# A change to a kernel

A Trainium2 kernel in raw Bass. Each change is traced through the code before it is run; then its result is given, and at the end why.

## The inputs

From the reference program:

~~~python
D_MODEL = 1024
BATCH = 1
SEQ = 256
DEPTH = 1
MEM_LEN = 256
HD = 64
SB_HEADS = 8
FOX_HEADS = 8
MEM_HEADS = 4
MEM_HD = 128
D_SB = SB_HEADS * HD
D_FOX = FOX_HEADS * HD
D_MEM = MEM_HEADS * MEM_HD
N_BRANCH = 3
D_FF = 4 * D_MODEL
BLOCK_Q = 128
EPS = 1e-6
NEG_INF = -1e30
SPLITS = (D_SB, D_SB, D_SB, D_FOX, D_FOX, D_FOX, FOX_HEADS, D_MEM, N_BRANCH * D_MODEL)
D_IN = sum(SPLITS)
DEPTH_2 = 2
N_A_LAYERS = DEPTH_2 // 2
N_B_LAYERS = DEPTH_2 - N_A_LAYERS
Q_BLOCK = 128
NEG_INF_2 = -1e30
NORM_EPS = 1e-6
NSA_HEADS = 16
NSA_GROUPS = 4
NSA_HPG = NSA_HEADS // NSA_GROUPS
NSA_DH = 64
CMP_BLOCK = 32
CMP_STRIDE = 16
CMP_HIDDEN = 256
SLC_BLOCK = 64
SLC_TOP = 16
WINDOW = 512
FORCE_SCORE = 1e4
NSA_IN_WIDTH = NSA_HEADS * NSA_DH + 6 * NSA_GROUPS * NSA_DH + 3 * NSA_HEADS
MLA_HEADS = 8
QK_NOPE = 128
QK_ROPE = 64
MLA_V = 128
Q_LORA = 384
KV_LORA = 256
ROPE_THETA = 10000.0
FFN_HIDDEN = -(-8 * D_MODEL // (3 * 256)) * 256
_drawn_inputs = setup_inputs
def setup_inputs(seed=0):
    out = dict(first_inputs(seed))
    for name, value in second_inputs(seed + 1).items():
        if name != "x":
            out[name + "_2"] = value
    return out
def setup_inputs(seed=0):
    import zlib
    import numpy as np
    out = dict(_drawn_inputs(seed))
    spreads = {}
    factors = {'g_mix_norm': 4.832,
     'g_mem_norm': 8.0,
     'g_fox_q': 8.0,
     'g_fox_k': 8.0,
     'g_mem_q': 8.0,
     'g_mem_k': 8.0,
     'g_mlp_norm': 2.959,
     'a_attn_norm_2': 7.691,
     'a_q_norm_2': 8.0,
     'a_kcmp_norm_2': 8.0,
     'a_kslc_norm_2': 8.0,
     'a_kwin_norm_2': 8.0,
     'a_cmp_pos_k_2': 8.0,
     'a_cmp_pos_v_2': 8.0,
     'a_cmp_k_b1_2': 8.0,
     'a_cmp_v_b1_2': 38.463,
     'kv_norm_2': 8.0,
     'kv_c_norm_2': 8.0,
     'kv_k_norm_2': 8.0,
     'b_attn_norm_2': 8.0,
     'b_q_a_norm_2': 8.0,
     'b_q_norm_2': 8.0,
     'ffn_norm_2': 4.067}
    for name, (base, spread) in spreads.items():
        noise = np.random.default_rng([zlib.crc32(name.encode()), seed]).standard_normal(out[name].shape)
        drawn = base * np.exp(spread * noise) if base else spread * noise
        out[name] = jnp.asarray(drawn.astype(out[name].dtype))
    for name, factor in factors.items():
        out[name] = (out[name] * factor).astype(out[name].dtype)
    return out
~~~

## The kernel

This version passes the check below. Parts that the changes do not touch are left out, as marked.

~~~python
from contextlib import ExitStack
from itertools import zip_longest
import numpy as np
import concourse.bass as bass
from concourse import mybir
F32 = mybir.dt.float32
F32R = mybir.dt.float32r
BF16 = mybir.dt.bfloat16
ALU = mybir.AluOpType
ACT = mybir.ActivationFunctionType
AX = mybir.AxisListType.X
EPS = 1e-6
NEG = -1e30
T = 256
D = 1024
CH = 2048
R_RAW, R_CUT = 3, 3
# ... lines 18 to 29 left out
def ins(name, *a, **k):
    return lambda e: OPS[name](e, *a, **k)
# ... lines 32 to 44 left out
def plan():
    out, off = [], 0
    for name, kt, widths in GEMMS:
        mine = []
        for b, w in enumerate(widths):
            per = 8 if w <= 256 else 4
# ... lines 51 to 58 left out
def columns():
    at, n = {}, 0
    for name, w in [
# ... lines 62 to 68 stand in the diff
        n += w
    return at, n
# ... lines 71 to 77 stand in the diff
    streams = {n: [] for n in names}
    count = {n: 0 for n in names}
    seen = {n: {} for n in names}
    sems = {n: ctx.enter_context(nc.semaphore("s_" + n)) for n in names}
    def sem(name):
        sems[name] = ctx.enter_context(nc.semaphore("s_" + name))
        return name
    def emit(eng, fn, waits, inc=True):
        for tok in waits:
# ... lines 87 to 89 left out
            if seen[eng].get(s, 0) < v:
                seen[eng][s] = v
                streams[eng].append(lambda e, s=s, v=v: e.wait_ge(sems[s], v))
        if inc:
            count[eng] += 1
            streams[eng].append(lambda e: fn(e).then_inc(sems[eng], 1))
# ... lines 96 to 98 left out
    def pe(fn, *waits, inc=True):
        return emit("pe", fn, waits, inc)
    def act(fn, *waits):
        return emit("act", fn, waits)
    def dve(fn, *waits):
        return emit("dve", fn, waits)
    def pool(fn, *waits):
        return emit("pool", fn, waits)
    def dma(eng, s, out, in_, *waits):
        count[s] = count.get(s, 0) + 16
        emit(eng, lambda e: e.dma_start(out, in_).then_inc(sems[s], 16), waits, inc=False)
        return (s, count[s])
    nt = [0]
    def sb(stack, shape, dt=F32):
        nt[0] += 1
        return stack.enter_context(nc.sbuf_tensor(f"t{nt[0]}", shape, dt))
    def copy(out, in_, *waits, scale=1.0):
        return act(ins("activation", out, in_, ACT.Copy, scale=scale), *waits)
    def tt(out, a, b, op, *waits, on=None):
        return (on or dve)(ins("tensor_tensor", out, a, b, op), *waits)
    def bc(ap, n):
        return ap.unsqueeze(2).to_broadcast([ap.shape[0], ap.shape[1], n])
    def bm(ap, n):
        return ap.unsqueeze(1).to_broadcast([ap.shape[0], n, ap.shape[1]])
    bank = [ctx.enter_context(nc.psum_tensor(f"ps{i}", [128, 512], F32)) for i in range(8)]
    raw = sb(ctx, [128, R_RAW, CH])
    whi = sb(ctx, [128, R_CUT, CH], F32R)
    wlo = sb(ctx, [128, R_CUT, CH], F32R)
    X = sb(ctx, [128, 2, D])
    HT = (sb(ctx, [128, 8, T], F32R), sb(ctx, [128, 8, T], F32R))
    C = sb(ctx, [128, MASK0])
# ... lines 130 to 136 left out
    def cst(name, rows=128):
        a, w = COLS[name]
        return C[0:rows, a:a + w] if a < MASK0 else late[0][0:rows, a - LATE0:a - LATE0 + w]
    late = []
    ident = cst("ident")
    cmaskb, smaskb, cmpmb = maskb[:, 0:128], maskb[:, 128:256], maskb[:, 256:736]
    used = [0]
    def cols(n):
        used[0] += n
        assert used[0] <= 640, used
        return small[:, used[0] - n:used[0]]
    t_id = dma("sp", sem("d_i"), C[:, 0:128], c_d[:, 0:128])
    tx = {}
    for c in range(2):
        for h in range(2):
            cs = slice(c * 512, (c + 1) * 512)
            tx[h, c] = dma("sp", sem(f"d_x{h}{c}"), X[:, h, cs], x_d[0, h * 128:(h + 1) * 128, cs])
    sem("d_m")
    sem("d_g0"), sem("d_g1")
    for i in range(R_RAW):
        sem(f"d_w{i}")
    g_tok = {}
    def gain_load(i, *waits):
        if i <= G_FF1:
            g_tok[i] = dma("pool", f"d_g{i % 2}", gB[:, i % 2, :], g_d[i:i + 1, :].to_broadcast([128, D]), *waits)
    gain_load(0)
    t_half = pool(ins("memset", half_[:], -0.5))
    t_idb = dve(ins("tensor_copy", identb[:], ident), t_id)
    raw_free = [[] for _ in range(R_RAW)]
# ... lines 166 to 171 stand in the diff
            i = st["load"]
            name, b, k, n, w, off = chunks[i]
            src = w_d[off:off + 128 * n * w].rearrange("(p c) -> p c", p=128)
            loaded[i] = dma("sp", f"d_w{i % R_RAW}", raw[:, i % R_RAW, 0:n * w], src, *raw_free[i % R_RAW])
            raw_free[i % R_RAW] = None
            st["load"] += 1
    slot_of = {}
    def cut_next():
# ... lines 180 to 185 stand in the diff
            g = cst(weight_gain[name])
            for j in range(n):
# ... lines 188 to 195 left out
        cutdone[i] = [t1, t2]
# ... lines 197 to 205 left out
    post = []
    def run_post():
        old = post[:]
        post.clear()
        for f in old:
            f()
    bank_free = [[] for _ in range(8)]
    g_turn = [0]
    pending = []
    def put_off(f, n=1, at=None):
        pending.insert(len(pending) if at is None else at, (n, f))
# ... lines 217 to 240 left out
    def gemm(name, A, ready, evac, pairs=((0, 1), (2, 3)), only=None):
# ... lines 242 to 272 left out
    def gemm_t(name, A, ready, evac, only=None):
# ... lines 274 to 311 left out
        _, _, _, n, w, _ = chunks[i]
        s = slot_of[i]
        k0 = tbank()
# ... lines 315 to 322 left out
        cut_free[s] = [t]
        t = copy(tmp, o, t)
        bank_free[k0] = [t]
# ... lines 326 to 331 left out
        for _ in zip_longest(product(name, *a, only=(0,)), product(name, *a, only=(1,))):
# ... lines 333 to 336 left out
        for _ in g:
# ... lines 338 to 342 left out
    def transposes(srcs, waits):
        k = tbank()
        for j, s in enumerate(srcs):
            n = s.shape[1]
            rows = s.shape[0]
            t = pe(ins("transpose", bank[k][0:n, j * 128:j * 128 + rows], s, ident[0:rows, 0:rows]),
                   t_id, *waits, *bank_free[k], inc=j == len(srcs) - 1)
        return k, t
    def tsplit(src, kt, h, dst, k0, *waits, key=None):
        hi, lo = dst
        toks = {}
        for b in range(0, kt, 4):
            n = min(4, kt - b)
            k, t = transposes([src[:, (b + j) * 128:(b + j + 1) * 128] for j in range(n)], waits)
# ... lines 357 to 365 left out
    def rstd(ss, n, a, b, *waits, on=None):
        t = (on or dve)(ins("tensor_scalar", ss, ss, a, b, ALU.mult, ALU.add), *waits)
# ... lines 368 to 372 left out
    def square_sum(src, ss, *waits):
        t = act(ins("activation", sqx[:, 0:src.shape[1]], src, ACT.Square, accum_out=ss), *waits, *sqx_free)
        sqx_free[:] = [t]
        return t
    def row_rstd(p, toks, r=None):
# ... lines 378 to 380 left out
    def stage(src, h, c, gi, dst, toks, *waits):
        cs = slice(c * 512, (c + 1) * 512)
        if gi is None:
            put_off(lambda: toks.update(tsplit(src[:, h, cs], 4, h, dst, 4 * c, *waits)))
            return
        t = tt(tmpa[:, h, cs], src[:, h, cs], gB[:, gi % 2, cs], ALU.mult, g_tok[gi], *waits, *tmp_free[h, c])
        def later():
            toks.update(tsplit(tmpa[:, h, cs], 4, h, dst, 4 * c, t))
            tmp_free[h, c] = [pe_now()]
        put_off(later)
        return t
# ... lines 392 to 411 stand in the diff
            rdy = u["ready"]()
            if u["mask"] is not None:
                m, c0 = u["mask"]
                w = m.shape[1]
# ... lines 416 to 425 stand in the diff
            mx = u["max"]
            t1 = dve(ins("tensor_reduce", mx, v, AX, ALU.max, negate=True), t)
            sc = [1.0] * nh
            if "scale" in u:
                t1 = tt(mx, mx, u["scale"][0], ALU.mult, t1, u["scale"][1])
# ... lines 431 to 442 stand in the diff
                    srcs.append(P[i % np_][:, a * nk + c:a * nk + min(c + 128, nk)])
            k, t = transposes(srcs, [info[i]])
            p_free[i % np_] = [t]
            rows = srcs[0].shape[1]
# ... lines 447 to 451 left out
            bank_free[k] = [t]
# ... lines 453 to 479 stand in the diff
    sbq, sbk = sb(L0, [128, 4, T]), sb(L0, [128, 4, T])
    sbv = sb(L0, [128, 2, 512])
    fxq_, fxk_ = sb(L0, [128, 8, T]), sb(L0, [128, 8, T])
    fxq, fxk = fxq_[0:66, :, :], fxk_[0:66, :, :]
# ... lines 484 to 486 left out
    mqT, mkT = sb(L0, [128, 4, T]), sb(L0, [128, 4, T])
    mv = sb(L0, [128, 2, 512])
    o_sb = (sb(L0, [128, 4, T], F32R), sb(L0, [128, 4, T], F32R))
    M0 = ExitStack()
    stg = sb(M0, [128, 2, 528])
# ... lines 492 to 496 left out
    tc_ = dma("pool", sem("d_c"), C[:, 128:MASK0], c_d[:, 128:MASK0], loaded[1])
    gain_load(1)
    tm = dma("pool", "d_m", memx[:], mem_d.rearrange("o (h p) d -> p (o h) d", p=128))
    t_mask = dma("pool", sem("d_k"), mask_stage, c_d[:, MASK0:LATE0])
# ... lines 501 to 516 left out
    stg_free = [[], []]
# ... lines 518 to 525 left out
        rel = []
        post.append(lambda: rel.append(tt(out, v, bc(ss, hd), ALU.mult, t, *free)))
        return rel
    def pairs_T(src, n, h, dst, tok, scale=None, d0=0):
        k, t = transposes([src[:, j * 128:(j + 1) * 128] for j in range(n)], [tok])
        p = bank[k][:, 0:n * 128].rearrange("p (k t) -> p k t", t=128)
        t1 = copy(dst[:, d0:d0 + n, h * 128:(h + 1) * 128], p, t, scale=1.0 if scale is None else scale)
        bank_free[k] = [t1]
        return t1, t
    def aug_T(src, n, h, dst, tok, g, d0=0):
        out = []
        for b in range(0, n, 4):
            m = min(4, n - b)
            k, t = transposes([src[:, b + j, :] for j in range(m)], tok)
            p = bank[k][0:66, 0:m * 128].rearrange("p (k t) -> p k t", t=128)
            t1 = copy(dst[:, d0 + b:d0 + b + m, h * 128:(h + 1) * 128], p, t, scale=g)
            bank_free[k] = [t1]
            out.append(t1)
        return out, t
    def ev_sbqk(b, h, ps, t):
        src = (fxv, stg)[b]
        t1 = copy(src[:, h, 0:512], ps, t, tok0["r"], scale=r0[:, h:h + 1])
# ... lines 548 to 566 left out
        t1 = act(ins("activation", na, z, ACT.Abs), t0)
        t1 = act(ins("activation", e_, na, ACT.Exp, scale=-1.0), t1)
        t1 = act(ins("activation", l, e_, ACT.Ln, bias=1.0), t1)
        t1 = dve(ins("scalar_tensor_tensor", out=f, in0=z, scalar=0.0, in1=l, op0=ALU.min, op1=ALU.subtract), t1)
# ... lines 571 to 582 left out
        bank_free[k] = [tF]
# ... lines 584 to 594 left out
        a, bb = (1.0, 64 * EPS) if b == 0 else (1.0 / 64, EPS)
        rel = head_norm(ps, 8, 64, a, bb, v[:, :, 0:64], (r0[:, h:h + 1], tok0["r"]), t, *stg_free[h])
        fcol, ocol = (64, 65) if b == 0 else (65, 64)
        src = FT[:, h, 40:48] if b == 0 else FT[:, h, 48:56]
        t1 = pool(ins("tensor_copy", v[:, :, fcol], src), tok0["F"], *stg_free[h])
        t2 = pool(ins("memset", v[:, :, ocol], 1.0), *stg_free[h])
# ... lines 601 to 606 left out
    def g_T(src, n, h, dst, tok, g, d0=0):
        k, t = transposes([src[:, j * 128:(j + 1) * 128] for j in range(n)], [tok])
        p = bank[k][:, 0:n * 128].rearrange("p (k t) -> p k t", t=128)
        t1 = copy(dst[:, d0:d0 + n, h * 128:(h + 1) * 128], p, t, scale=g)
        bank_free[k] = [t1]
# ... lines 612 to 614 left out
        rel = head_norm(ps, 4, 128, 1.0, 128 * EPS, v, (r0[:, h:h + 1], tok0["r"]), t, *stg_free[h])
# ... lines 616 to 625 left out
        rel = head_norm(ps, 4, 128, 1.0 / 128, EPS, v, (rm[:, h:h + 1], t_rm), t, *stg_free[h])
# ... lines 627 to 682 left out
        for _ in g:
# ... lines 684 to 691 left out
        t1 = act(ins("activation", o, ps, ACT.Tanh, scale=rh[:, h:h + 1]), t, tok0["rh"], t_mem_used)
# ... lines 693 to 695 left out
    def tick():
        step()
        next(gate_gen, None)
    o_fx = (sb(L0, [128, 4, T], F32R), sb(L0, [128, 4, T], F32R))
    o_tok = tmpa[:, :, 0:512]
    sb_view = [[x[:, 2 * j:2 * j + 2, :].rearrange("p a t -> p (a t)") for j in range(2)] for x in (sbq, sbk)]
    def finish_into(dst, h, nh, dv, sums, done):
        def f(ob, t):
            r = cols(nh)
            t1 = dve(ins("reciprocal", r, sums), t)
            t2 = tt(dst.rearrange("p (n d) -> p n d", d=dv), ob[:, 0:nh * dv].rearrange("p (n d) -> p n d", d=dv),
                    bc(r, dv), ALU.mult, t1, *o_free[h])
            done(h, t2)
            return [t2]
        return f
    sb_used = pe_now()
    o_free = [[sb_used], [sb_used]]
    units = []
    def done_branch(i):
        def f(h, t):
            def later():
                t_oT[i].update(tsplit(o_tok[:, h, :], 4, h, o_fx if i == 1 else HT, 0, t))
                o_free[h] = tmp_free[h, 0] = tmp_free[h, 1] = [pe_now()]
            if i == 1:
                put_off(later, 2)
            else:
                after_gates.append(later)
        return f
    after_gates = []
    for h in range(2):
# ... lines 726 to 751 stand in the diff
        put_off(f)
# ... lines 753 to 765 left out
        t1 = tt(mtmp[:, h, :], ps, g, ALU.mult, t, tg, t_attn_used, *mt_free[h])
        t2 = t_mg[h, nb] = tt(o, o, mtmp[:, h, :], ALU.add, t1, t_mg[h, nb], on=pool if b % 3 == 1 else dve)
# ... lines 768 to 774 left out
    def residual(name, A, ready, nxt=(), scale=None):
        p, tq, toks = [cols(2), cols(2)], [], [{} for _ in nxt]
        last = [None]
        def ev_res(b, h, ps, t):
# ... lines 779 to 785 left out
            if not nxt:
                t_out.append(dma("sp", sem(f"d_o{h}{b}"), out_d[0, h * 128:(h + 1) * 128, cs], o, t1))
# ... lines 788 to 799 left out
    tc_ = dma("pool", sem("d_l"), late[0][:], c_d[:, LATE0:], nx[1][1])
    def ffn(up, down, kt, swiglu, nx, nxt):
        t_h, (r, t_r) = nx
# ... lines 803 to 852 left out
        F.close()
# ... lines 854 to 878 stand in the diff
    def dup_T(i, h, t1, t2):
        k, tp = transposes([dup[:, i, h, g, :, :].rearrange("p a d -> p (a d)") for g in range(4)], [t1, t2])
        p = bank[k][:, :].rearrange("p (g t) -> p g t", t=128)
        t3 = copy(KD[i][0:64, :, h * 128:(h + 1) * 128], p[0:64], tp)
        if h == 0:
            t4 = dve(ins("tensor_copy", KD[i][64:128, :, 0:127], p[64:128, :, 1:128]), tp)
        else:
# ... lines 886 to 901 stand in the diff
            rel = []
            for i in range(2):
                src = ps[:, i * 256:(i + 1) * 256].rearrange("p (g d) -> p g d", d=64)
                t1 = copy(dup[:, i, h, :, 0, :], src, t, t_r, scale=r[:, h:h + 1])
                t2 = pool(ins("tensor_copy", dup[:, i, h, :, 1, :], dup[:, i, h, :, 0, :]), t1)
                put_off(lambda i=i, t1=t1, t2=t2: dup_T(i, h, t1, t2), 2)
# ... lines 908 to 921 stand in the diff
    def ev_ngate(h, ps, t):
        o = ng[:, h, :]
        t1 = act(ins("activation", o, ps, ACT.Tanh, scale=rh[:, h:h + 1]), t, t_rh)
        t2 = dve(ins("tensor_scalar", o, o, 0.5, 0.5, ALU.mult, ALU.add), t1)
# ... lines 926 to 933 left out
    t_blk = []
    for i, pos in enumerate(("posk", "posv")):
        for g in range(4):
# ... lines 937 to 965 stand in the diff
        t = tt(y, x, x, ALU.mult, t)
# ... lines 967 to 969 left out
        def rest():
            t1 = dve(ins("tensor_scalar", y, y, 0.5, 0.5, ALU.mult, ALU.add), t)
            t1 = tt(y, x, y, ALU.mult, t1)
            def later():
                k, tp = transposes([y[:, 0:128], y[:, 128:256]], [t1])
# ... lines 975 to 982 left out
    def compressed(i):
        w2 = cst("w2k" if i == 0 else "w2v")
        ob = tbank()
# ... lines 986 to 994 left out
        t1 = act(ins("activation", sqx[0:60, 0:64], o, ACT.Square, accum_out=ss), t, *sqx_free)
        sqx_free[:] = [t1]
# ... lines 997 to 1007 stand in the diff
    put_off(lambda: compressed(1), at=1)
# ... lines 1009 to 1012 left out
    units = []
# ... lines 1014 to 1016 left out
    ORDER = (1, 2, 0)
    def fin_nsa(br, h, hg, sums):
        def f(ob, t):
            f8 = cols(8)
            g = ng[:, h, :].rearrange("p (n c) -> p n c", c=3)[:, hg * 8:(hg + 1) * 8, br]
            t1 = dve(ins("reciprocal", f8, sums), t)
            t1 = tt(f8, f8, g, ALU.mult, t1, tn["g", h])
            dst = ot[:, h, hg * 512:(hg + 1) * 512]
            o3 = ob[:, :].rearrange("p (n d) -> p n d", d=64)
            if br == ORDER[0]:
                t_ot[h, hg] = tt(dst.rearrange("p (n d) -> p n d", d=64), o3, bc(f8, 64), ALU.mult, t1)
                return [t_ot[h, hg]]
            tmp = ob_tmp[:, hg, :]
            t2 = tt(tmp.rearrange("p (n d) -> p n d", d=64), o3, bc(f8, 64), ALU.mult, t1, *ob_free[hg])
            t3 = t_ot[h, hg] = tt(dst, dst, tmp, ALU.add, t2, t_ot[h, hg], on=pool if br == ORDER[1] else dve)
            ob_free[hg] = [t3]
            if br == ORDER[2]:
                put_off(lambda: t_w.update(tsplit(dst, 4, h, *((o_lo, 0) if hg == 0 else (HT, 4)), t3, key=4 * hg)), 2)
            return [t2]
# ... lines 1036 to 1071 stand in the diff
    A = ExitStack()
    kpe = sb(A, [128, 2, 64])
    vv = sb(A, [128, 2, D])
    qn, kn = sb(A, [128, 8, T]), sb(A, [128, 8, T])
    low = (sb(A, [128, 5, T], F32R), sb(A, [128, 5, T], F32R))
    b0 = COLS["b1k"][0] - LATE0
    tabs = late[0][:, b0:b0 + 512].rearrange("p (i h j d) -> p i h j d", i=2, h=2, j=4)
    stg = sb(A, [128, 2, D])
    rk = sb(A, [128, 2, 64])
    qr, kr = sb(A, [64, 8, T]), sb(A, [64, 8, T])
    qraw = sb(A, [128, 2, 1536])
    knr = sb(A, [128, 2, D])
    t_h, (r, t_r) = nx
# ... lines 1085 to 1094 left out
    def rope(src, n, i, h, out, waits, on):
# ... lines 1096 to 1098 left out
        t = [tt(p[j], (x1, x2, x1, x2)[j], bm(tabs[:, i, h, j, :], n), ALU.mult, t_tab, *waits, *rt_free, *tmp_all(), on=on)
# ... lines 1100 to 1105 left out
    scl = {}
    ksum, qsum = cols(32), cols(32)
    def low_rank(k0, n, gcol, key):
        def f(b, h, ps, t):
            ss = cols(1)
            w = n * 128
            t1 = act(ins("activation", sqx[:, 0:w], ps[:, 0:w], ACT.Square, scale=r[:, h:h + 1], accum_out=ss), t, t_r,
                     *sqx_free)
            sqx_free[:] = [t1]
            if key == "c":
                ta["kc", h] = act(ins("activation", sqx[:, 256:320], ps[:, 256:320], ACT.Square, scale=r[:, h:h + 1],
                                      accum_out=ksum[:, h * 8:h * 8 + 1]), t, t_r, *sqx_free)
                sqx_free[:] = [ta["kc", h]]
                t1 = ta["kpe", h] = copy(kpe[:, h, :], ps[:, 256:320], t, t_r, scale=r[:, h:h + 1])
            c = tmpa[:, h, 512:512 + w] if key == "c" else tmpa[:, h, 0:w]
            t2 = tt(c, ps[:, 0:w], cst(gcol), ALU.mult, t1, tc_, *tmp_all())
            t3 = rstd(ss, 1, 1.0 / w, EPS, t1, on=pool)
            scl[key, h] = ss, tt(ss, ss, r[:, h:h + 1], ALU.mult, t3, on=pool)
            def later():
                ta.setdefault(key, {}).update(tsplit(c, n, h, low, k0, t2, key=0))
                tmp_free[h, key == "c"] = [pe_now()]
            put_off(later, 1 if key == "c" else 2)
            return [t1, t2]
# ... lines 1129 to 1148 left out
        kc, kn_ = ksum[:, h * 8:h * 8 + 1], ksum[:, 16 + h * 8:24 + h * 8]
# ... lines 1150 to 1153 left out
        t5 = tt(r3, rk[:, h, :].unsqueeze(1).to_broadcast([128, 8, 64]), bc(kn_, 64), ALU.mult, *ta["rk", h], t, *ro_free[h],
                *tmp_all(), on=pool)
# ... lines 1156 to 1167 left out
        dst = knr if b < 2 else vv
        s, t_s = scl["c", h]
        t1 = ta["kv", b, h] = copy(dst[:, h, (b % 2) * 512:(b % 2 + 1) * 512], ps, t, t_s, scale=s)
# ... lines 1171 to 1183 left out
        t1 = copy(o, ps, t, t_s, scale=s)
# ... lines 1185 to 1204 left out
    units = []
    t_w = {}
    om = stg
    def fin_mla(h, c, sums):
        def f(ob, t):
            f4 = cols(4)
            t1 = dve(ins("reciprocal", f4, sums), t)
            o = om[:, h, c * 512:(c + 1) * 512]
            t2 = tt(o.rearrange("p (n d) -> p n d", d=128), ob[:, :].rearrange("p (n d) -> p n d", d=128), bc(f4, 128),
                    ALU.mult, t1, *s_free[h])
            put_off(lambda: t_w.update(tsplit(o, 4, h, *((low, 0) if c == 0 else (HT, 4)), t2, key=4 * c)), 2)
            return [t2]
        return f
    def rdy_mla(h, c):
        return lambda: [*tq[h, c], *[t for a in range(h + 1) for t in tk[a, c]]]
    def vr_mla(h, c):
        return lambda: [ta["kv", 2 + c, a] for a in range(h + 1)]
    for c in range(2):
        for h in range(2):
# ... lines 1224 to 1241 stand in the diff
        for c in range(2):
            tmp_free[h, c] = [pe_now(), *rt_free]
# ... lines 1244 to 1246 left out
    for s, v in t_out:
        streams["sp"].append(lambda e, s=s, v=v: e.wait_ge(sems[s], v))
    with nc.Block() as block:
        @block.tensor
        def _(e):
# ... lines 1252 to 1254 left out
        def _(e):
# ... lines 1256 to 1275 left out
    br = [i["w_branch_sb"][0], i["w_branch_fox"][0], i["w_branch_mem"][0]]
# ... lines 1277 to 1296 left out
def constants(i):
    f = np.float32
    c = np.zeros((128, NCOL), f)
    def put(name, v):
        a, w = COLS[name]
        v = np.asarray(v, f)
        c[:v.shape[0], a:a + w] = v.reshape(v.shape[0], w)
# ... lines 1304 to 1312 left out
    j = np.arange(60) % 15
    own = (np.arange(60) // 15)[None, :] == np.arange(4)[:, None]
# ... lines 1315 to 1326 stand in the diff
    put("sin", np.sin(ang))
# ... lines 1328 to 1337 stand in the diff
    put_in("gqq", i["b_q_norm_2"][0, 0:128].reshape(128, 1))
    put_in("grk", np.broadcast_to(i["kv_k_norm_2"][128:192], (128, 64)))
# ... lines 1340 to 1347 left out
    put_in("w2v", i["a_cmp_v_w2_2"][0].reshape(2, 128, 64).transpose(1, 0, 2).reshape(128, 128))
    put_in("bf", np.broadcast_to(i["b_forget"][0], (128, 8)))
# ... lines 1350 to 1355 stand in the diff
    i = {n: np.asarray(v) for n, v in inputs.items()}
    chunks, total = plan()
# ... lines 1358 to 1365 left out
    for name, b, k, n, width, off in chunks:
        m = w[name][k * 128:(k + n) * 128, first[name, b]:first[name, b] + width]
        stream[off:off + 128 * n * width] = m.reshape(n, 128, width).transpose(1, 0, 2).ravel()
# ... lines 1369 to 1375 stand in the diff
    build(nc, *args, out)
    r = run_bass_kernel_spmd(nc, [{f"in_{n}": a for n, a in arrays.items()}], core_ids=[0])
    return r.results[0]["out_0"]
~~~

## The check

Each version is built for the chip and then run in the instruction-level simulator with its race detector on. The run must end, and the outputs must be finite and agree with the reference within bounds. A version can fail by a data race, a semaphore race, a deadlock, NaN or inf, wrong values, a read of memory that it has not written, or a refusal by the build. The simulator fills memory that was never written with NaN and refuses most reads of bytes that still belong to an earlier tile.

## Change 1, to the kernel above

~~~diff
--- before.py
+++ after.py
@@ -62,7 +62,7 @@
             ("ident", 128), ("negl", 128), ("negone", 128), ("upper", 128), ("one", 128), ("gfq", 1), ("gfk", 1),
             ("gmq", 1), ("gmk", 1), ("bf", 8),
             ("cmask", 128), ("smask", 128), ("cmpm", 480),
-            ("rowv", 2), ("qaug", 64), ("kaug", 4), ("caug", 2), ("cos", 64), ("sin", 64), ("gnq", 1), ("gnc", 1),
+            ("rowv", 2), ("cos", 64), ("sin", 64), ("gnq", 1), ("gnc", 1),
             ("gns", 1), ("gnw", 1), ("gkk", 1), ("gqq", 1), ("posk", 16), ("posv", 16), ("b1k", 256), ("b1v", 256), ("gkv", 8), ("gmla", 8),
             ("w2k", 128), ("w2v", 128), ("grk", 64), ("grq", 64), ("gkc", 256), ("gqa", 384)]:
         at[name] = (n, w)
@@ -71,7 +71,7 @@
 COLS, NCOL = columns()
 MASK0, LATE0 = COLS["cmask"][0], COLS["rowv"][0]
 G_MIX, G_MEM, G_MLP, G_NSA, G_FF0, G_FF1 = range(6)
-def build(nc, x_d, mem_d, w_d, c_d, g_d, out_d):
+def build(nc, x_d, mem_d, w_d, c_d, g_d, p_d, out_d):
     chunks, _ = plan()
     ctx = ExitStack()
     names = ["pe", "act", "dve", "pool", "sp"]
@@ -166,6 +166,7 @@
     cut_free = [[] for _ in range(R_CUT)]
     loaded, cutdone = {}, {}
     st = {"load": 0, "cut": 0}
+    plain = {"cmpk", "cmpv"}
     weight_gain = {"kva": "gkv", "qa": "gmla"}
     def fill():
         while st["load"] < len(chunks) and raw_free[st["load"] % R_RAW] is not None:
@@ -180,6 +181,8 @@
         i = st["cut"]
         name, b, k, n, w, off = chunks[i]
         st["cut"] += 1
+        if name in plain:
+            return
         s = slot_of[i] = i % R_CUT
         r, h, l = raw[:, i % R_RAW, 0:n * w], whi[:, s, 0:n * w], wlo[:, s, 0:n * w]
         if name in weight_gain:
@@ -392,20 +395,20 @@
     def pe_now():
         return ("pe", count["pe"])
     def attention(store, units, free, s_banks=(6, 7), o_banks=(2, 3), lag=1, tick=step):
-        run_post()
         P, PT = store
         np_, nt_, ns_ = len(P), len(PT), len(s_banks)
         p_free, pt_free = [free] * np_, [free] * nt_
         n = len(units)
         groups = []
         for u in units:
-            if u["group"] not in groups:
-                groups.append(u["group"])
+            for hd in u["heads"]:
+                if hd["group"] not in groups:
+                    groups.append(hd["group"])
         info = {}
         def stage_a(i):
             u = units[i]
             k = s_banks[i % ns_]
-            nk = u["heads"][0]["keys"]
+            nk = u["keys"]
             nh = len(u["heads"])
             v = bank[k][:, 0:nh * nk].rearrange("p (a k) -> p a k", k=nk)
             first = True
@@ -416,10 +419,12 @@
                 pe(ins("matmul", v[:, :, c0:c0 + w], identb[:], bm(m, nh), start=True, stop=False, skip_group_check=True),
                    t_idb, t_mask, *rdy, *bank_free[k], inc=False)
                 first = False
-            for a, hd in enumerate(u["heads"]):
-                o = bank[k][:, a * nk:(a + 1) * nk]
-                for z, (l, r) in enumerate(hd["products"]):
-                    end = z == len(hd["products"]) - 1 and a == nh - 1
+            for a, (c0, w, prods) in enumerate(u["products"]):
+                for z, (l, r) in enumerate(prods):
+                    o = bank[k][:, c0:c0 + w]
+                    if len(r.shape) == 3:
+                        o = o.rearrange("p (a k) -> p a k", a=r.shape[1])
+                    end = z == len(prods) - 1 and a == len(u["products"]) - 1
                     t = pe(ins("matmul", o, l, r, start=first, stop=end, skip_group_check=True),
                            *rdy, *bank_free[k], inc=end)
                     first = False
@@ -431,12 +436,12 @@
                 sc = [u["scale"][0][:, a:a + 1] for a in range(nh)]
             for a in range(nh):
                 t = act(ins("activation", P[i % np_][:, a * nk:(a + 1) * nk], bank[k][:, a * nk:(a + 1) * nk], ACT.Exp,
-                            bias=mx[:, a:a + 1], scale=sc[a], accum_out=u["sum"][:, a:a + 1]), t1, *p_free[i % np_])
+                            bias=mx[:, a:a + 1], scale=sc[a], accum_out=u["sum"][a]), t1, *p_free[i % np_])
             bank_free[k] = [t]
             info[i] = t
         def stage_b(i):
             u = units[i]
-            nk = u["heads"][0]["keys"]
+            nk = u["keys"]
             srcs = []
             for a in range(len(u["heads"])):
                 for c in range(0, nk, 128):
@@ -453,27 +458,34 @@
             info[i] = t
         def stage_c(i):
             u = units[i]
-            ob = o_banks[groups.index(u["group"]) % len(o_banks)]
             z = 0
             vrdy = u["vready"]()
             for hd in u["heads"]:
                 vs = hd["values"]
+                ob = o_banks[groups.index(hd["group"]) % len(o_banks)]
                 for c, (rows, v) in enumerate(vs):
-                    t = pe(ins("matmul", bank[ob][:, hd['o']:hd['o'] + v.shape[1]], PT[i % nt_][0:rows, z * 128:(z + 1) * 128], v, start=c == 0, stop=c == len(vs) - 1),
-                        info[i], *vrdy, *bank_free[ob],
-                        inc=hd is u["heads"][-1] and c == len(vs) - 1)
+                    t = pe(ins("matmul", bank[ob][:, hd['o']:hd['o'] + v.shape[1]],
+                               PT[i % nt_][0:rows, z * 128:(z + 1) * 128], v, start=c == 0, stop=c == len(vs) - 1),
+                           info[i], *vrdy, *bank_free[ob], inc=hd is u["heads"][-1] and c == len(vs) - 1)
                     z += 1
             pt_free[i % nt_] = [t]
-            if u["last"] is not None:
-                bank_free[ob] = u["last"](bank[ob], t)
+            for g, f in u["last"].items():
+                ob = o_banks[groups.index(g) % len(o_banks)]
+                bank_free[ob] = f(bank[ob], t)
         for i in range(n + lag + 1):
-            if i < n:
+            early = i < n and units[i].get("before") is not None
+            if early:
+                units[i]["before"]()
+            elif i < n:
                 stage_a(i)
             if 0 <= i - lag < n:
                 stage_b(i - lag)
             if 0 <= i - lag - 1 < n:
                 stage_c(i - lag - 1)
-            tick()
+            if early:
+                stage_a(i)
+            if i > 0:
+                tick()
         pending[:] = [(1, f) for _, f in pending]
     L0 = ExitStack()
     FT = sb(L0, [128, 2, 64])
@@ -726,26 +738,29 @@
         nkb, per = h + 1, 4 // (h + 1)
         sums = cols(8)
         for u0 in range(0, 8, per):
-            hs = []
+            hs, pr = [], []
             for n in range(u0, u0 + per):
-                hs.append(dict(products=[(fxq[:, n, h * 128:(h + 1) * 128], fxk[:, n, 0:128 * nkb])],
-                               keys=128 * nkb,
+                pr.append(((n - u0) * 128 * nkb, 128 * nkb, [(fxq[:, n, h * 128:(h + 1) * 128], fxk[:, n, 0:128 * nkb])]))
+                hs.append(dict(group=("fox", h),
                                values=[(128, fxv[:, b, n * 64:(n + 1) * 64]) for b in range(nkb)], o=n * 64))
-            units.append(dict(heads=hs, mask=(cmaskb, 128 * h), group=("fox", h), max=cols(per), sum=sums[:, u0:u0 + per],
+            units.append(dict(products=pr, heads=hs, keys=128 * nkb, mask=(cmaskb, 128 * h), max=cols(per),
+                              sum=[sums[:, n:n + 1] for n in range(u0, u0 + per)],
                               ready=lambda: [t for b in range(2) for g in range(2) for t in tok0["fx", b, g]],
                               vready=lambda: [tok0["fxv", 0], tok0["fxv", 1]],
-                              last=finish_into(o_tok[:, h, :], h, 8, 64, sums, done_branch(1))
-                              if u0 + per == 8 else None))
+                              last={("fox", h): finish_into(o_tok[:, h, :], h, 8, 64, sums, done_branch(1))}
+                              if u0 + per == 8 else {}))
     for h in range(2):
         sums = cols(4)
         for u0 in range(0, 4, 2):
-            hs = [dict(products=[(mqT[:, n, h * 128:(h + 1) * 128], mkT[:, n, :])], keys=256,
-                       values=[(128, mv[:, b, n * 128:(n + 1) * 128]) for b in range(2)], o=n * 128)
-                  for n in range(u0, u0 + 2)]
-            units.append(dict(heads=hs, mask=None, group=("mem", h), max=cols(2), sum=sums[:, u0:u0 + 2],
+            two = range(u0, u0 + 2)
+            pr = [((n - u0) * 256, 256, [(mqT[:, n, h * 128:(h + 1) * 128], mkT[:, n, :])]) for n in two]
+            hs = [dict(values=[(128, mv[:, b, n * 128:(n + 1) * 128]) for b in range(2)], o=n * 128, group=("mem", h))
+                  for n in two]
+            units.append(dict(products=pr, heads=hs, keys=256, mask=None, max=cols(2), sum=[sums[:, n:n + 1] for n in two],
                               ready=lambda: [tok0["mq", 0], tok0["mq", 1], tok0["mk", 0], tok0["mk", 1]],
                               vready=lambda: [tok0["mv", 0], tok0["mv", 1]],
-                              last=finish_into(o_tok[:, h, :], h, 4, 128, sums, done_branch(2)) if u0 == 2 else None))
+                              last={("mem", h): finish_into(o_tok[:, h, :], h, 4, 128, sums, done_branch(2))}
+                              if u0 == 2 else {}))
     attention(sb_view, units, [sb_used], tick=tick)
     run(gate_gen)
     for f in after_gates:
@@ -854,25 +869,27 @@
         return nx
     nx = ffn("up", "down", 32, False, nx, (G_NSA,))
     N = ExitStack()
-    nq = sb(N, [66, 16, T])
-    ks, kw = sb(N, [66, 4, T]), sb(N, [66, 4, T])
+    qA, qB = sb(N, [128, 8, T], F32R), sb(N, [72, 8, T], F32R)
+    kA, kB = sb(N, [128, 4, 2, T], F32R), sb(N, [72, 4, 2, T], F32R)
+    cA, cB = sb(N, [128, 60], F32R), sb(N, [72, 2, 60], F32R)
     vs_, vw = sb(N, [128, 2, 256]), sb(N, [128, 2, 256])
-    kcT = sb(N, [66, 60])
     vc = sb(N, [60, 64])
-    kst = sb(N, [60, 66])
+    kst = sb(N, [60, 128])
     ng = sb(N, [128, 2, 48])
-    stg = sb(N, [128, 2, 528])
+    stg = sb(N, [128, 2, 1024])
     hid = [sb(N, [128, 2, 60]) for _ in range(2)]
     N2 = ExitStack()
     KD = [sb(N2, [128, 4, T]) for _ in range(2)]
-    blk = sb(N2, [128, 16, 60])
-    blks = [(sb(N2, [128, 16, 60], F32R), sb(N2, [128, 16, 60], F32R)) for _ in range(2)]
+    blk = [sb(N2, [128, 16, 60]) for _ in range(2)]
     dup = sb(N2, [128, 2, 2, 4, 2, 64])
     gx, gy = sb(N2, [60, 2, 256]), sb(N2, [60, 2, 256])
     ngt = sb(N2, [48, T])
     t_h, (r, t_r) = nx
     rh = cols(2)
     t_rh = pool(ins("tensor_scalar", rh, r, 0.5, None, ALU.mult), t_r)
+    t_pos = [dma("pool", sem(f"d_p{i}"), dst[64:72].rearrange(f), p_d[:, a:b].bitcast(F32R), t_r)
+             for i, (dst, f, a, b) in enumerate(((qB, "p n t -> p (n t)", 0, 2048), (kB, "p g b t -> p (g b t)", 2048, 4096),
+                                                 (cB, "p g k -> p (g k)", 4096, 4216)))]
     tn = {}
     stg_free = [[], []]
     kd_tok = [[], []]
@@ -886,16 +903,32 @@
             t4 = dve(ins("tensor_copy", KD[i][64:128, :, 127:255], p[64:128, :, :]), tp)
         bank_free[k] = [t3, t4]
         kd_tok[i] += [t3, t4]
+    def stack_T(v, h, A, B, g, low, waits):
+        toks = []
+        for b in range(0, v.shape[1], 4):
+            k, t = transposes([v[:, b + j, :] for j in range(4)], waits)
+            p = bank[k][:, :].rearrange("p (n t) -> p n t", t=128)
+            a, bb = (x[:, b:b + 4, h * 128:(h + 1) * 128] for x in (A, B))
+            t1 = copy(a, p, t, scale=g)
+            t2 = pool(ins("tensor_copy", bb[0:64], a[0:64].bitcast(F32)), t1)
+            t3 = dve(ins("scalar_tensor_tensor", out=a[low], in0=p[low], scalar=g[low], in1=a[low].bitcast(F32),
+                         op0=ALU.mult, op1=ALU.subtract), t1, t2)
+            bank_free[k] = [t1, t3]
+            toks += [t2, t3]
+        return toks, t
+    LOW_Q, LOW_K = slice(64, 128), slice(0, 64)
     def ev_q(b, h, ps, t):
-        v = stg[:, h, :].rearrange("p (n d) -> p n d", d=66)
+        v = stg[:, h, :].rearrange("p (n d) -> p n d", d=128)
         rel = head_norm(ps, 8, 64, 1.0, 64 * EPS, v[:, :, 0:64], (r[:, h:h + 1], t_r), t, *stg_free[h])
-        a = h * 32 + b * 16
-        t1 = pool(ins("tensor_copy", v[:, :, 64:66], cst("qaug")[:, a:a + 16].rearrange('p (n c) -> p n c', c=2)),
-                  tc_, *stg_free[h])
+        both = []
+        post.append(lambda: both.append(pool(ins("tensor_copy", v[:, :, 64:128], v[:, :, 0:64]), *rel)))
         def later():
-            tn["q", b, h], tp = aug_T(v, 8, h, nq, [*rel, t1], cst("gnq", 66), d0=b * 8)
+            tn["q", b, h], tp = stack_T(v, h, qA, qB, cst("gnq"), LOW_Q, [*rel, *both])
             stg_free[h] = [tp]
-        put_off(later, 2)
+        if b == 0:
+            put_off(later, 2)
+        else:
+            tn["later", h] = later
         return rel
     def ev_nsa(b, h, ps, t):
         if b == 0:
@@ -908,14 +941,16 @@
                 rel = [t1]
             return rel
         else:
-            dst, dv, g = ((ks, vs_, "gns"), (kw, vw, "gnw"))[b - 1]
-            v = stg[:, h, 0:264].rearrange("p (n d) -> p n d", d=66)
+            br = b - 1
+            dv, g = ((vs_, "gns"), (vw, "gnw"))[br]
+            v = stg[:, h, 0:512].rearrange("p (n d) -> p n d", d=128)
             tn["v", b, h] = copy(dv[:, h, :], ps[:, 256:512], t, t_r, scale=r[:, h:h + 1])
             rel = head_norm(ps[:, 0:256], 4, 64, 1.0 / 64, EPS, v[:, :, 0:64], (r[:, h:h + 1], t_r), t, tn["v", b, h],
-                           *stg_free[h])
-            t1 = pool(ins("tensor_copy", v[:, :, 64:66], bm(cst("kaug")[:, h * 2:h * 2 + 2], 4)), tc_, *stg_free[h])
+                            *stg_free[h])
+            both = []
+            post.append(lambda: both.append(pool(ins("tensor_copy", v[:, :, 64:128], v[:, :, 0:64]), *rel)))
             def later():
-                tn["k", b, h], tp = aug_T(v, 4, h, dst, [*rel, t1], cst(g, 66))
+                tn["k", b, h], tp = stack_T(v, h, kA[:, :, br, :], kB[:, :, br, :], cst(g), LOW_K, [*rel, *both])
                 stg_free[h] = [tp]
             put_off(later, 2)
             return rel
@@ -937,29 +972,24 @@
             v = KD[i][:, g, :].rearrange("p (j k c) -> p j k c", k=8, c=2)
             for a in range(2):
                 src = v[:, a:a + 15, :, 0].rearrange("p j k -> p k j")
-                dst = blk[:, a * 8:(a + 1) * 8, g * 15:(g + 1) * 15]
+                dst = blk[i][:, a * 8:(a + 1) * 8, g * 15:(g + 1) * 15]
                 pos_ = cst(pos)[:, a * 8:(a + 1) * 8]
-                t = tt(dst, src, bc(pos_, 15), ALU.add, *kd_tok[i], tc_, *(t_blk[0] if i else []))
-        t1 = copy(blks[i][0][:], blk[:], t)
-        t_blk.append([t1, tt(blks[i][1][:], blk[:], blks[i][0][:].bitcast(F32), ALU.subtract, t1)])
+                t = tt(dst, src, bc(pos_, 15), ALU.add, *kd_tok[i], tc_)
+        t_blk.append(t)
     thin("ngate", op_h, t_h, ngt[:], ev_ngate)
     run(gemm("nsq0", op_h, t_h, lambda b, h, ps, t: ev_q(0, h, ps, t)))
     def mlp(i, name, b1):
         o = bank[6 + i][0:60, 0:256]
-        hi, lo = blks[i]
         for c in [c for c in range(len(chunks)) if chunks[c][0] == name]:
             assert used_chunks[0] == c
             used_chunks[0] += 1
             prepare(c)
-            s, k0 = slot_of[c], chunks[c][2]
+            k0 = chunks[c][2]
             for j in range(8):
-                k = k0 + j
-                wh, wl = whi[:, s, j * 256:(j + 1) * 256], wlo[:, s, j * 256:(j + 1) * 256]
-                pe(ins("matmul", o, hi[:, k, :], wh, start=k == 0, stop=False), *t_blk[i], *cutdone[c], *bank_free[6 + i],
-                   inc=False)
-                pe(ins("matmul", o, hi[:, k, :], wl, start=False, stop=False), inc=False)
-                t = pe(ins("matmul", o, lo[:, k, :], wh, start=False, stop=k == 15), inc=j == 7)
-            cut_free[s] = [t]
+                t = pe(ins("matmul", o, blk[i][:, k0 + j, :], raw[:, c % R_RAW, j * 256:(j + 1) * 256],
+                           start=k0 + j == 0, stop=k0 + j == 15), t_blk[i], loaded[c], *bank_free[6 + i], inc=j == 7)
+            raw_free[c % R_RAW] = [t]
+            fill()
         x, y = gx[:, i, :], gy[:, i, :]
         t = tt(x, o, cst(b1, 60), ALU.add, t, tc_)
         bank_free[6 + i] = [t]
@@ -997,11 +1027,18 @@
         t1 = rstd(ss, 1, 1.0 / 64, EPS, t1)
         t1 = dve(ins("tensor_scalar", kst[:, 0:64], o, ss, None, ALU.mult), t1)
         bank_free[ob] = [t1]
-        t2 = pool(ins("tensor_copy", kst[:, 64:66], cst('caug', 60)), tc_)
+        t2 = pool(ins("tensor_copy", kst[:, 64:128], kst[:, 0:64]), t1)
         def later():
             k, t3 = transposes([kst[:]], [t1, t2])
-            tn["kc"] = copy(kcT[:], bank[k][0:66, 0:60], t3, scale=cst("gnc", 66))
-            bank_free[k] = [tn["kc"]]
+            p = bank[k][:, 0:60]
+            t4 = copy(cA[:], p, t3, scale=cst("gnc"))
+            tn["kc"] = []
+            for g in range(2):
+                tn["kc"].append(pool(ins("tensor_copy", cB[0:64, g, :], cA[0:64].bitcast(F32)), t4))
+            t5 = dve(ins("scalar_tensor_tensor", out=cA[LOW_K], in0=p[LOW_K], scalar=cst("gnc")[LOW_K],
+                         in1=cA[LOW_K].bitcast(F32), op0=ALU.mult, op1=ALU.subtract), t4, *tn["kc"])
+            tn["kc"].append(t5)
+            bank_free[k] = [t4, t5]
         put_off(later, at=1)
     run(gemm("nsq1", op_h, t_h, lambda b, h, ps, t: ev_q(1, h, ps, t)))
     put_off(lambda: compressed(0), at=0)
@@ -1036,36 +1073,45 @@
         return f
     def rdy_nsa(br, h, hg):
         def f():
-            if br == 0:
-                return [*tn["q", hg, h], tn["kc"]]
-            return [*tn["q", hg, h], *[t for a in range(h + 1) for t in tn["k", br, a]]]
+            k = tn["kc"] if br == 0 else [t for a in range(h + 1) for b in (1, 2) for t in tn["k", b, a]]
+            return [*tn["q", hg, h], *k, *t_pos]
         return f
     def vr_nsa(br, h):
-        return lambda: [tn["vc"]] if br == 0 else [tn["v", br, a] for a in range(h + 1)]
+        return lambda: [tn["vc"]] if br == 0 else [tn["v", b, a] for b in (1, 2) for a in range(h + 1)]
+    def later_queries():
+        for h in range(2):
+            tn["later", h]()
     for hg in range(2):
         for h in range(2):
-            for br in ORDER:
-                sums = cols(8)
-                nkb = 1 if br == 0 else h + 1
-                per = 4 // nkb
-                for u0 in range(0, 8, per):
-                    hs = []
-                    for n in range(hg * 8 + u0, hg * 8 + u0 + per):
-                        q = nq[:, n, h * 128:(h + 1) * 128]
-                        g = n // 4
-                        o = (n % 8) * 64
-                        if br == 0:
-                            hs.append(dict(products=[(q, kcT[:])], keys=60, values=[(60, vc[:])], o=o))
-                        else:
-                            kk, vv = ((ks, vs_), (kw, vw))[br - 1]
-                            hs.append(dict(products=[(q, kk[:, g, 0:128 * nkb])], keys=128 * nkb,
-                                           values=[(128, vv[:, b, g * 64:(g + 1) * 64]) for b in range(nkb)], o=o))
-                    mask = (cmpmb[:, (h * 4 + g) * 60:(h * 4 + g + 1) * 60], 0) if br == 0 else (cmaskb, 128 * h)
-                    units.append(dict(heads=hs, mask=mask, group=("nsa", h, br, hg), max=cols(per),
-                                      sum=sums[:, u0:u0 + per], ready=rdy_nsa(br, h, hg), vready=vr_nsa(br, h),
-                                      last=fin_nsa(br, h, hg, sums) if u0 + per == 8 else None))
+            sums = [cols(8) for _ in range(3)]
+            nkb = h + 1
+            hs_ = slice(h * 128, (h + 1) * 128)
+            per = 2 // nkb
+            for u0 in range(0, 8, per):
+                ns = range(u0, u0 + per)
+                w = 256 * nkb
+                pr, hs = [], []
+                for n in ns:
+                    g = (hg * 8 + n) // 4
+                    ks_ = slice(0, 128 * nkb)
+                    pr.append(((n - u0) * w, w, [(qA[:, n, hs_], kA[:, g, :, ks_]), (qB[:, n, hs_], kB[:, g, :, ks_])]))
+                    for br, dv in ((1, vs_), (2, vw)):
+                        hs.append(dict(values=[(128, dv[:, b, g * 64:(g + 1) * 64]) for b in range(nkb)], o=n * 64,
+                                       group=(hg, h, br)))
+                units.append(dict(products=pr, heads=hs, keys=128 * nkb, mask=(cmaskb, 128 * h), max=cols(len(hs)),
+                                  sum=[sums[br][:, n:n + 1] for n in ns for br in (1, 2)], ready=rdy_nsa(1, h, hg),
+                                  vready=vr_nsa(1, h), before=later_queries if (hg, h, u0) == (1, 0, 0) else None,
+                                  last={(hg, h, br): fin_nsa(br, h, hg, sums[br]) for br in (1, 2)} if u0 + per == 8 else {}))
+            for u0 in range(0, 8, 4):
+                ns = range(u0, u0 + 4)
+                pr = [((n - u0) * 60, 60, [(qA[:, n, hs_], cA[:]), (qB[:, n, hs_], cB[:, hg, :])]) for n in ns]
+                hs = [dict(values=[(60, vc[:])], o=n * 64, group=(hg, h, 0)) for n in ns]
+                g = h * 4 + hg * 2 + u0 // 4
+                units.append(dict(products=pr, heads=hs, keys=60, mask=(cmpmb[:, g * 60:(g + 1) * 60], 0), max=cols(4),
+                                  sum=[sums[0][:, n:n + 1] for n in ns], ready=rdy_nsa(0, h, hg), vready=vr_nsa(0, h),
+                                  last={(hg, h, 0): fin_nsa(0, h, hg, sums[0])} if u0 == 4 else {}))
     attention([[sb(N, [128, 512]) for _ in range(3)], [sb(N, [128, 512]) for _ in range(2)]], units, [],
-              s_banks=(6, 7, 0), lag=2)
+              s_banks=(6, 7, 0), o_banks=(2, 3, 1), lag=2)
     nx = residual("nwo", parts(o_lo, range(4)) + parts(HT, range(4, 8)), t_w, (G_FF0,))
     N.close()
     nx = ffn("gu0", "dn0", 22, True, nx, (None,))
@@ -1224,18 +1270,18 @@
             nkb, per = h + 1, 4 // (h + 1)
             sums = cols(4)
             for u0 in range(0, 4, per):
-                hs = []
-                for n in range(c * 4 + u0, c * 4 + u0 + per):
-                    hs.append(dict(products=[(qn[:, n, h * 128:(h + 1) * 128], kn[:, n, 0:128 * nkb]),
-                                             (qr[:, n, h * 128:(h + 1) * 128], kr[:, n, 0:128 * nkb])],
-                                   keys=128 * nkb,
-                                   values=[(128, vv[:, b, n * 128:(n + 1) * 128]) for b in range(nkb)],
-                                   o=(n % 4) * 128))
-                n0 = c * 4 + u0
-                units.append(dict(heads=hs, mask=(cmaskb, 128 * h), group=("mla", h, c), max=cols(per),
-                                  scale=(scl["q", h][0][:, n0:n0 + per], scl["q", h][1]),
-                                  sum=sums[:, u0:u0 + per], ready=rdy_mla(h, c), vready=vr_mla(h, c),
-                                  last=fin_mla(h, c, sums) if u0 + per == 4 else None))
+                hs, pr = [], []
+                ns = range(c * 4 + u0, c * 4 + u0 + per)
+                for n in ns:
+                    pr.append(((n - ns[0]) * 128 * nkb, 128 * nkb,
+                               [(qn[:, n, h * 128:(h + 1) * 128], kn[:, n, 0:128 * nkb]),
+                                (qr[:, n, h * 128:(h + 1) * 128], kr[:, n, 0:128 * nkb])]))
+                    hs.append(dict(values=[(128, vv[:, b, n * 128:(n + 1) * 128]) for b in range(nkb)],
+                                   o=(n % 4) * 128, group=("mla", h, c)))
+                units.append(dict(products=pr, heads=hs, keys=128 * nkb, mask=(cmaskb, 128 * h), max=cols(per),
+                                  scale=(scl["q", h][0][:, ns[0]:ns[0] + per], scl["q", h][1]),
+                                  sum=[sums[:, n % 4:n % 4 + 1] for n in ns], ready=rdy_mla(h, c), vready=vr_mla(h, c),
+                                  last={("mla", h, c): fin_mla(h, c, sums)} if u0 + per == 4 else {}))
     attention([[knr[:, 0, 0:512], knr[:, 0, 512:1024], knr[:, 1, 0:512]], [qraw[:, 0, 0:512], qraw[:, 1, 0:512]]],
               units, [], s_banks=(6, 7, 0), lag=2)
     for h in range(2):
@@ -1315,12 +1361,6 @@
     ok = own[None, None] & (16 * j[None, None, None, :] + 31 <= t[:, :, None, None])
     put("cmpm", np.where(ok, 0.0, NEG).reshape(128, 480))
     put("rowv", t >= 31)
-    sl = (f(2.0) ** (f(-8.0) * np.arange(1, 17, dtype=f) / f(16))).astype(f)
-    q = np.stack([np.broadcast_to(-sl * t[:, :, None].astype(f), (128, 2, 16)),
-                  np.broadcast_to(sl, (128, 2, 16))], -1)
-    put("qaug", q)
-    put("kaug", np.stack([np.ones((128, 2)), t], -1))
-    put("caug", np.stack([np.ones(60), 16 * j + 15.5], -1))
     inv = (f(10000.0) ** (-np.arange(0, 64, 2, dtype=f) / f(64))).astype(f)
     ang = t[:, :, None].astype(f) * inv
     put("cos", np.cos(ang))
@@ -1328,10 +1368,11 @@
     def put_in(name, v):
         a, w = COLS[name]
         c[:v.shape[0], a:a + w] = v
-    for name, key in (("gfq", "g_fox_q"), ("gfk", "g_fox_k"), ("gnq", "a_q_norm_2"), ("gnc", "a_kcmp_norm_2"),
-                      ("gns", "a_kslc_norm_2"), ("gnw", "a_kwin_norm_2")):
+    for name, key in (("gfq", "g_fox_q"), ("gfk", "g_fox_k")):
         put_in(name, i[key].reshape(64, 1))
         c[64:66, COLS[name][0]] = 1.0
+    for name, key in (("gnq", "a_q_norm_2"), ("gnc", "a_kcmp_norm_2"), ("gns", "a_kslc_norm_2"), ("gnw", "a_kwin_norm_2")):
+        put_in(name, np.concatenate([i[key].reshape(64, 1)] * 2))
     put_in("gmq", i["g_mem_q"].reshape(128, 1))
     put_in("gmk", i["g_mem_k"].reshape(128, 1))
     put_in("gkk", i["kv_k_norm_2"][0:128].reshape(128, 1))
@@ -1350,6 +1391,27 @@
     put_in("gkc", np.broadcast_to(i["kv_c_norm_2"], (128, 256)))
     put_in("gqa", np.broadcast_to(i["b_q_a_norm_2"][0], (128, 384)))
     return c
+def position_rows():
+    f = np.float32
+    def high(x):
+        return ((x.view(np.uint32) + 0x800) & np.uint32(0xFFFFF000)).view(f)
+    sl = (f(2.0) ** (f(-8.0) * np.arange(1, 17, dtype=f) / f(16))).astype(f)
+    t = np.arange(T, dtype=f)
+    q = np.zeros((2, 4, 8, T), f)
+    q[:, 0] = (-sl[:, None] * t).reshape(2, 8, T)
+    q[:, 2] = np.broadcast_to(sl[:, None], (16, T)).reshape(2, 8, T)
+    for a in (0, 2):
+        x = q[:, a].copy()
+        q[:, a] = high(x)
+        q[:, a + 1] = x - q[:, a]
+    k = np.zeros((2, 4, 4, 2, T), f)
+    c = np.zeros((2, 4, 2, 60), f)
+    for hg in range(2):
+        k[hg, 0:2, 2 * hg:2 * hg + 2] = 1.0
+        k[hg, 2:4, 2 * hg:2 * hg + 2] = t
+        c[hg, 0:2, hg] = 1.0
+        c[hg, 2:4, hg] = 16 * (np.arange(60) % 15) + 15.5
+    return np.concatenate([x.reshape(8, -1) for x in (q, k, c)], 1)
 def kernel(**inputs):
     import concourse.bacc as bacc
     from concourse.bass_utils import run_bass_kernel_spmd
@@ -1369,7 +1431,7 @@
     gains = np.stack([i["g_mix_norm"][0], i["g_mem_norm"][0], i["g_mlp_norm"][0], i["a_attn_norm_2"][0],
                       i["ffn_norm_2"][0], i["ffn_norm_2"][1]])
     arrays = {"x": np.ascontiguousarray(i["x"]), "mem": np.ascontiguousarray(i["mem"]), "w": stream,
-              "c": constants(i), "g": gains}
+              "c": constants(i), "g": gains, "p": position_rows()}
     nc = bacc.Bacc("TRN2", target_bir_lowering=False, num_devices=1)
     args = [nc.dram_tensor(f"in_{n}", a.shape, F32, kind="ExternalInput").ap() for n, a in arrays.items()]
     out = nc.dram_tensor("out_0", (1, T, D), F32, kind="ExternalOutput").ap()
~~~

### Trace

1. Hunks, in order.
- Columns: `qaug`, `kaug`, `caug` leave the late constant area.
- `build` gains `p_d`.
- `plain = {"cmpk", "cmpv"}`: those chunks skip the cut and stay in `raw`.
- `attention`: the opening `run_post()` goes, `groups` is built per head, products and heads are separated, `last` becomes a dict, `before` is added, and the tick at i = 0 goes.
- Fox and mem units are reshaped.
- NSA tensors: `qA,qB,kA,kB,cA,cB`, a wider `stg`, two `blk`. Position DMAs use new semaphores `d_p0..2`.
- `stack_T` replaces `aug_T` in `ev_q` and `ev_nsa`.
- `mlp` reads `blk` and `raw` directly.
- `compressed` fills `cA`, `cB`.
- NSA units use o_banks (2,3,1).
- MLA units are reshaped.
- Constants: doubled gains and `position_rows`.

2. Columns. `qaug` 64 + `kaug` 4 + `caug` 2 = 70 columns fewer. Both `columns()` and `constants` drop them, and no printed user remains. `p` has 2048 + 2048 + 120 = 4216 columns, matching the slices 0:2048, 2048:4096 and 4096:4216. Closed.

3. Can the plain chunks starve the ring? Each cmp matrix has 16 k-tiles of width 256. Eight tiles per chunk gives two chunks each, say c, c+1, c+2, c+3. A skipped cut leaves `raw_free[i % 3]` as None until `raw_free[c % R_RAW] = [t]` and `fill()`. After c's matmuls, slot c%3 is free for c+3; after c+1, for c+4. With three raw slots, a lookahead of two always has its chunk loaded. `prepare` is left out, so its exact lookahead is unseen. Each read waits `loaded[c]`, and each reload waits for the PE token. Nothing printed fails.

4. Attention core, NSA h=0: `per = 2`, w = 256, four heads of 128 keys, 512 columns. h=1: `per = 1`, w = 512, two heads of 256 keys. The moving operand `kA[:, g, :, ks_]` is [128,2,128] or [128,2,256], and `o` is rearranged with a = 2, so shapes agree. One matmul fills at most one 2 KiB bank. Head order is (n,1),(n,2), which matches the column order and the `sum` list order. Compressed units have 4·60 = 240 columns.

5. Output banks. Groups appear as (0,0,1),(0,0,2),(0,0,0),(0,1,1)..., so banks run 2,3,1,2. Two live branches sit in different banks. Within a bank each head finishes its c=0, c=1 pair before the next `start`, so the Trainium skill's PSUM rule that `first_mm` clears the bank's bits does no harm. `fin_nsa` meets branches 1, 2, 0 in the order that `ORDER` expects. Closed for the printed lines.

6. Numerics. `copy(a, p, t, scale=g)` writes the rounded value to 128 partitions, and `bb[0:64]` copies it. The `subtract` then leaves p·g − hi in 64:128 for q and 0:64 for k. Product A is hi·lo + lo·hi and product B is hi·hi plus positions. Position rows 0-3 serve hg 0 and rows 4-7 serve hg 1; the k rows are zero for the other half's groups. Sound.

7. Does the reuse of `qA`,`qB` for hg=1 race? `later_queries` runs before `stage_a` of the first hg=1 unit. Its ACT copy waits on a PE transpose issued after all hg=0 score matmuls, and the Trainium skill's TensorE page states that MATMULs complete in program order. The pool copy waits on `t1`, and the DVE write waits on both. Ordered.

8. `post` and its removed `run_post()`. In `ev_q`, the normalisation lambda is appended first and the `both` lambda second, so `*rel` is filled when `both` runs. Whether `step` or `gemm` drains `post` after the last evacuation is in omitted lines, so this stays unsettled.

9. Operands of `stack_T`: in0 is in PSUM, in1 and the scalar in SBUF, all starting at partition 64 (q) or 0 (k). There is one PSUM tensor input. Pool touches only SBUF. `cA` follows the same pattern and `t5` waits `*tn["kc"]`. Legal.

10. Space: new q/k tensors take 32 KiB against 24; `stg` grows 2·496·4 = 3968 bytes; `blk` storage falls from five 3840-byte tensors to two. While `N2` is open, net growth is near 1 KiB per partition. The `cols` draw is unchanged: 96 sums and 96 maxima. The full total cannot be formed.

11. Which waits left with the removed `kaug` copy? Old code: `t1 = pool(ins("tensor_copy", v[:, :, 64:66], bm(cst("kaug")...)), tc_, *stg_free[h])`, and the transposes waited `[*rel, t1]`. So ACT's read of the gain followed: DMA `d_l` → pool → PE → ACT. New code: pool copies `v[:, :, 0:64]`, waiting only `*rel`. PE waits `[*rel, *both]`. ACT then runs `copy(a, p, t, scale=g)` with `g = cst("gns")` or `cst("gnw")`.

12. Where do `gns` and `gnw` live? They come after `rowv`, so `cst` takes them from `late[0]`. That tensor is written by `tc_ = dma("pool", sem("d_l"), late[0][:], c_d[:, LATE0:], nx[1][1])`. Does another wait cover the read? `rel` comes from `head_norm` with `t`, `t_r`, `tn["v", b, h]` and `stg_free`; none is `tc_`. The `t_pos` DMAs wait `t_r`, and `t_rh` waits `t_r`. `dup_T` waits nothing on `d_l`. Here sharing the pool queue alone gives no cover: the Trainium skill's DMA page says only the full completion semaphore shows that the data landed.

13. Does DVE meet `tc_` earlier? The first printed wait after that DMA is now the `tt(dst, src, bc(pos_, 15), ALU.add, *kd_tok[i], tc_)` in the block build. It needs `kd_tok`, made by `dup_T` during the NSA key gemm. The k `later` calls are queued `put_off(later, 2)` in that gemm, so at least the first (b=1) transposes and gain reads are emitted before that add. The q gains are covered: `nsq0` runs after it, so `rel` on DVE carries the wait. `gnc` is covered likewise.

14. The same missing edge hits DVE's `scalar=g[low]` in the k path, since its waits are `t1, t2` only. The body of `ffn` is left out and might wait on `d_l`, though its printed signature passes no late constant. The old explicit `tc_` in the k evacuation is the only printed ordering there, and it is gone.

15. Weighing. Shapes, banks, positions and chunk reuse hold. The foremost fault is the DMA write of `late[0]` against ACT's and DVE's reads of `gns` in `stack_T`, with no printed wait ordering them. Timing would likely give right values because the FFN takes long, so the race detector is the place where it would show. The unseen drain of `post` is a lesser doubt of the same class. The forecast is a data race.

Verdict before the run: it fails with a data race (chance of passing: 40 in 100).

### Result

The version failed with a data race.

~~~text
RaceCondition: Single-core race (core 0)
READ(t35) without proper synchronization with prior op WRITE(t35) that updates s_d_l to 16, but this READ only waited on s_d_l >= 0. The prior op is SDMA packets on SWDGE queue 0 (qPoolDynamic) engines 0,1,2,3,4,5,6,7,8,9,10,11,12,13,14,15 (#8 on engine 0).
Prior Instruction I-10366 :  PL DMACopy wait:S[s_pool]>=59 out=[dt.float32@t35_set:[[1720, 128], [1, 1720]]] in=[dt.float32@in_c_set+1388:[[3108, 128], [1, 1720]]] queue=qPoolDynamic mode=Copy oob_is_err=True cce_op=AluOpType.bypass single_packet=False ant_dge_precooked=False  update:S[s_d_l]+=16
Current Instruction I-7795 : ACT Activation wait:S[s_pe]>=259 out=[dt.float32r@t42_set:[[2048, 128], [512, 4], [1, 128]]] in=[dt.float32@ps5_set:[[512, 128], [1, 512]], 0, dt.float32@t35_set+132:[[1720, 128], [1, 1]], 0] func=ActivationFunctionType.Copy  update:S[s_act]++1
~~~

## Trying a fix

Steps 11 to 13 found this fault. The ACT read of `t35` at 132 is column `gns` of `late[0]`, after `rowv`, `cos`, `sin`, `gnq`, `gnc` (2+64+64+1+1). It waits `s_pe` 259, but never `s_d_l` 16, which `stack_T` must supply.

~~~diff
--- before.py
+++ after.py
@@ -910,5 +910,5 @@
             p = bank[k][:, :].rearrange("p (n t) -> p n t", t=128)
             a, bb = (x[:, b:b + 4, h * 128:(h + 1) * 128] for x in (A, B))
-            t1 = copy(a, p, t, scale=g)
+            t1 = copy(a, p, t, tc_, scale=g)
             t2 = pool(ins("tensor_copy", bb[0:64], a[0:64].bitcast(F32)), t1)
             t3 = dve(ins("scalar_tensor_tensor", out=a[low], in0=p[low], scalar=g[low], in1=a[low].bitcast(F32),
~~~

ACT now waits for the full count of `d_l` before its first gain read in `stack_T`, and DVE's `scalar=g[low]` follows through `t1`. Later ACT reads, `gnc` included, come after that wait in ACT's stream. No instruction, tile or DMA is added, and the DMA depends on nothing in this section, so no deadlock follows. The remaining risk is a second race, perhaps from the removed `run_post()`, or wrong values that the first report hid. Chance of passing: 77 in 100.

The patched version passed the check.

The run confirms that the added wait removes the race and that none shows behind it in the simulator; the patched version was not run on a chip. It cures the fault: the wait stands before a copy that needs the loaded gain. "which `stack_T` must supply" is too strict: a `tc_` wait on the new Pool copy would also do. "No instruction" overlooks the `e.wait_ge(sems[s], v)` that `emit` appends.

## Why change 1 failed

The rule is in the Trainium skill's DMA page: only the full completion semaphore shows that the data landed. Before the change the Pool copy of `kaug` waited for `tc_` and the transposes waited for that copy, which protected ACT's gain read. A chip has no ordering in the failing version either and could scale keys by stale bytes (not run).

The trace in hindsight. The forecast was right. Steps 11 to 13 decided it. Step 14 left open whether the left-out `ffn` body waits on `d_l`; the message shows no such wait reaching this read. Its DVE read is covered in the patched version through `t1`. Step 8's doubt about the drain of `post` and step 3's about `prepare` rested on left-out lines; both stand unchanged in the patched version, so they raise no fault in the simulator. Step 15's remark that values would likely be right is a guess, not run.

To carry over. When a helper copy is removed or replaced, list the waits it carried and check every later reader that relied on them indirectly, especially ACT or DVE scalar operands held in a tensor that a DMA loads late.
